# A change to a kernel

A Trainium2 kernel in raw Bass. Each change is traced through the code before it is run; then its result is given, and at the end why.

## The inputs

From the reference program:

~~~python
D_MODEL = 2048
BATCH = 1
SEQ = 256
DEPTH = 1
ATTN_WIDTH = D_MODEL // 2
CONV_WIDTH = D_MODEL - ATTN_WIDTH
D_MIX = ATTN_WIDTH + CONV_WIDTH
DIFF_HEAD_DIM = 64
N_DIFF_HEADS = ATTN_WIDTH // (2 * DIFF_HEAD_DIM)
CONV_KERNEL = 31
Q_BLOCK = 128
PEER_HEADS = 8
PEER_KEYS = 128
N_EXPERTS = PEER_KEYS * PEER_KEYS
PEER_TOPK = 16
PEER_KEY_DIM = 256
PEER_TOK_BLOCK = 64
EPS = 1e-6
IN_COLS = 3 * ATTN_WIDTH + 2 * CONV_WIDTH
kernel_name = "hybrid_diffattn_conformer_peer_block"
_drawn_inputs = setup_inputs
def setup_inputs(seed: int = 0) -> dict:
    key = jax.random.key(seed)
    ks = jax.random.split(key, 24)
    D = D_MODEL
    f32 = jnp.float32
    nrm = lambda k, shape, s: jax.random.normal(k, shape, f32) * s
    gain = lambda k, shape: 1.0 + nrm(k, shape, 0.05)
    return {
        "x": nrm(ks[0], (BATCH, SEQ, D), 1.0),
        "c": nrm(ks[1], (BATCH, D), 1.0),
        "w_ada": nrm(ks[2], (DEPTH, D, 6 * D), 0.2 * D ** -0.5),
        "b_ada": nrm(ks[3], (DEPTH, 6 * D), 0.01),
        "g_pre_mix": gain(ks[4], (DEPTH, D)),
        "g_post_mix": gain(ks[5], (DEPTH, D)),
        "g_pre_ffn": gain(ks[6], (DEPTH, D)),
        "g_post_ffn": gain(ks[7], (DEPTH, D)),
        "w_in": nrm(ks[8], (DEPTH, D, IN_COLS), D ** -0.5),
        "lambda_q1": nrm(ks[9], (DEPTH, DIFF_HEAD_DIM), 0.1),
        "lambda_k1": nrm(ks[10], (DEPTH, DIFF_HEAD_DIM), 0.1),
        "lambda_q2": nrm(ks[11], (DEPTH, DIFF_HEAD_DIM), 0.1),
        "lambda_k2": nrm(ks[12], (DEPTH, DIFF_HEAD_DIM), 0.1),
        "g_subln": gain(ks[13], (DEPTH, 2 * DIFF_HEAD_DIM)),
        "conv_w": nrm(ks[14], (DEPTH, CONV_KERNEL, CONV_WIDTH), CONV_KERNEL ** -0.5),
        "conv_b": nrm(ks[15], (DEPTH, CONV_WIDTH), 0.01),
        "conv_ln_g": gain(ks[16], (DEPTH, CONV_WIDTH)),
        "conv_ln_b": nrm(ks[17], (DEPTH, CONV_WIDTH), 0.01),
        "w_out": nrm(ks[18], (DEPTH, D_MIX, D), D_MIX ** -0.5),
        "peer_wq": nrm(ks[19], (DEPTH, D, PEER_HEADS * PEER_KEY_DIM), D ** -0.5),
        "peer_k1": nrm(ks[20], (DEPTH, PEER_KEYS, PEER_KEY_DIM // 2), (PEER_KEY_DIM // 2) ** -0.5),
        "peer_k2": nrm(ks[21], (DEPTH, PEER_KEYS, PEER_KEY_DIM // 2), (PEER_KEY_DIM // 2) ** -0.5),
        "peer_u": nrm(ks[22], (DEPTH, N_EXPERTS, D), D ** -0.5),
        "peer_v": nrm(ks[23], (DEPTH, N_EXPERTS, D), (PEER_HEADS * PEER_TOPK) ** -0.5),
    }
def setup_inputs(seed=0):
    import zlib
    import numpy as np
    out = dict(_drawn_inputs(seed))
    spreads = {}
    factors = {'g_pre_mix': 3.672,
     'g_post_mix': 4.355,
     'g_post_ffn': 8.0,
     'lambda_q1': 8.0,
     'lambda_k1': 8.0,
     'lambda_k2': 31.777,
     'g_subln': 5.113,
     'conv_b': 8.0,
     'conv_ln_g': 5.733,
     'conv_ln_b': 8.0,
     'lambda_q2': 2.778}
    for name, (base, spread) in spreads.items():
        noise = np.random.default_rng([zlib.crc32(name.encode()), seed]).standard_normal(out[name].shape)
        drawn = base * np.exp(spread * noise) if base else spread * noise
        out[name] = __import__('jax').numpy.asarray(drawn.astype(out[name].dtype))
    for name, factor in factors.items():
        out[name] = (out[name] * factor).astype(out[name].dtype)
    return out
~~~

## The kernel

This version passes the check below. Parts that the changes do not touch are left out, as marked.

~~~python
from contextlib import ExitStack
import math
import concourse.bass as bass
from concourse import mybir
P = 128
D = 2048
T = 256
TD = 192
TS = T - TD
SLICES = P // TS
KC = D // P
HEADS = 8
HEAD_DIM = 64
TAPS = 31
PAD = TAPS - 1
CONV_CHUNKS = 8
# ... lines 17 to 21 left out
SCALE = 1.0 / math.sqrt(HEAD_DIM)
SLOPES = [2.0 ** (-8.0 * (h + 1.0) / HEADS) for h in range(HEADS)]
# ... lines 24 to 29 left out
PAIRS = HEADS // 2
QK_BLOCKS = 4
SLOTS = 4
EXPERT_BLOCKS = KEYS
def at(i, step, first):
    return first if i is None else i * step + first
class Phase:
    def __init__(self, before, n, per, plain=()):
# ... lines 38 to 43 left out
        self.h_end = self.h + n * self.splits
        assert self.splits % 2 == 0
    def nth(self, j):
        return self.h + sum(k not in self.plain for k in range(j))
    def count(self, j, i, back=0):
        return at(i, self.splits, self.nth(j) + 1 - back)
PH_WQ = Phase(None, BLOCKS // 4, 8)
PH_UP = Phase(PH_WQ, EXPERT_BLOCKS // 32, 16)
PH_MID = Phase(PH_UP, EXPERT_BLOCKS // 32, 16, plain=(1, 3, 7, 9, 11, 15))
PH_ROUTE = Phase(PH_MID, EXPERT_BLOCKS // 16, 16)
PH_DOWN = Phase(PH_ROUTE, EXPERT_BLOCKS // 8, 16)
N_A, N_W = 5 * KC, 2 * KC + 6 * PAIRS
# ... lines 56 to 67 stand in the diff
B_END = B_UP + EXPERT_BLOCKS
GROUPS = EXPERT_BLOCKS // 4
TOKEN_GROUPS = TD // 4
ROWS = PEER_HEADS * TOPK // SLICES
USE_FIRST, MASK_FIRST, PUT_FIRST = (5, 7, 9, 11, 13, 15), (4, 6, 8, 10, 12, 14), (7, 9, 11, 13, 15, 15)
USE, MASK, PUT = (1, 4, 6, 9, 12, 14), (0, 3, 5, 8, 11, 13), (3, 6, 8, 11, 14, 15)
DOTS_MID_FIRST, DOTS_MID = tuple(range(8, 16)), (1, 2, 5, 6, 9, 10, 13, 14)
DOTS_ROUTE_FIRST = DOTS_ROUTE = (0, 1, 3, 4, 5, 6, 8, 9, 11, 12, 13, 14)
N_MID_FIRST, N_MID, N_ROUTE_FIRST, N_ROUTE = (len(h) // 2 for h in (DOTS_MID_FIRST, DOTS_MID, DOTS_ROUTE_FIRST,
                                                                   DOTS_ROUTE))
ROW_MID = N_MID_FIRST
ROW_ROUTE_FIRST = ROW_MID + N_MID * (PH_MID.n - 1)
# ... lines 80 to 88 left out
def build_block(nc, x, c, c_row, w_ada, w_gate_f, b_cols, g_cols, rows, w_front, lambdas, g_subln, conv_w,
                conv_vecs, peer_wq, peer_keys, peer_u, u_rows, peer_v, out):
    with ExitStack() as ctx:
        def sb(name, shape, dt=F32):
            return ctx.enter_context(nc.sbuf_tensor(name, shape, dt))
        def sem(name):
            return ctx.enter_context(nc.semaphore(name))
# ... lines 96 to 99 left out
        def region(start, *shape):
            n = int(math.prod(shape))
            v = big[:, start:start + n]
            if len(shape) == 2:
                v = v.rearrange("p (a b) -> p a b", b=shape[1])
            if len(shape) == 3:
                v = v.rearrange("p (a b c) -> p a b c", b=shape[1], c=shape[2])
            return v
# ... lines 108 to 113 left out
        upad = region(10240, CONV_CHUNKS, T + PAD)
        mix_junk = region(10240, D)
        convT = region(12528, CONV_CHUNKS, T)
        sig = region(14576, CONV_CHUNKS, T)
        conv_sq = region(14576, CONV_CHUNKS, T)
        yT = region(16624, HEADS, T)
        qk = region(18672, 2 * QK_BLOCKS, T)
        v_tok = region(20720, 2, 2, T)
        acc_last = region(18672, D)
        gate_in_ring = region(20736, 2, D)
        probs = region(21744, 2, 2, 384)
        aT = region(23280, 2, 384)
        distm = region(24048, 384)
        o_n = region(24432, 2, T)
        conv_wt = region(24944, CONV_CHUNKS, TAPS)
        conv_v = region(25192, 3, CONV_CHUNKS)
        lam_in = region(25216, 4, HEAD_DIM)
# ... lines 131 to 136 stand in the diff
        squares = region(8192, 8, 512)
        s_all = region(12288, 16, 2 * KEYS)
        rt = 0
        h_twice = region(8192, KC, P)
        h_tok = region(28672, D)
        acc = region(28672, D)
        f_second = region(12288, D)
        gate_f = region(4096, D)
        st = region(rt, 2, KEYS)
        st2 = region(rt + 256, 2, KEYS)
        cand = region(rt + 512, TOPK, TOPK)
        cand2 = region(rt + 768, TOPK * TOPK)
# ... lines 149 to 212 left out
        mod_first = [sem(f"mod_first{j}") for j in range(SLOTS)]
        mod_in = [sem(f"mod_in{j}") for j in range(SLOTS)]
        w_in = [sem(f"w_in{j}") for j in range(SLOTS)]
        mod_used, w_used = sem("mod_used"), sem("w_used")
        c_in, x_in, small_in, bias_in, last_bias_in = (sem("c_in"), sem("x_in"), sem("small_in"), sem("bias_in"),
                                                       sem("last_bias_in"))
        late_in, g_row_in = sem("late_in"), sem("g_row_in")
        hi_ready, lo_ready, split_used, ada_used = (sem("hi_ready"), sem("lo_ready"), sem("split_used"),
                                                    sem("ada_used"))
        gemm_evac = sem("gemm_evac")
        consts, pool = sem("consts"), sem("pool")
        vec, s_first = sem("vec"), sem("s_first")
        silu_c = sem("silu_c")
        x_sq, x_var, x_root, x_diag, xn_ready = (sem("x_sq"), sem("x_var"), sem("x_root"), sem("x_diag"),
                                                 sem("xn_ready"))
# ... lines 228 to 233 stand in the diff
        o_ready, o_ss, o_var, o_root, o_rcp = sem("o_ready"), sem("o_ss"), sem("o_var"), sem("o_root"), sem("o_rcp")
        on_ready, oT_ready, y_ready = sem("on_ready"), sem("oT_ready"), sem("y_ready")
        lam_dots, lam_e = sem("lam_dots"), sem("lam_e")
        chan_sum = sem("chan_sum")
        ln_sum, ln_mean, ln_cent, ln_sq, ln_var, ln_root, ln_n, z_ready = (
            sem("ln_sum"), sem("ln_mean"), sem("ln_cent"), sem("ln_sq"), sem("ln_var"), sem("ln_root"),
            sem("ln_n"), sem("z_ready"))
        gate_sum_ready, gate_made = sem("gate_sum_ready"), sem("gate_made")
        mix_first = sem("mix_first")
        mix_sq, mix_gated, m_var, m_root = sem("mix_sq"), sem("mix_gated"), sem("m_var"), sem("m_root")
        x2_ready, x2_sq, x2_var, x2_root, x2_diag = (sem("x2_ready"), sem("x2_sq"), sem("x2_var"),
# ... lines 245 to 272 left out
        N_SMALL, N_LATE = 4, 4
        block = ctx.enter_context(nc.Block())
        def mod_arrived(n):
            if n < A_GATE:
                return mod_first[n % SLOTS], 16 * (n // SLOTS + 1)
            return mod_in[n % SLOTS], 16 * ((n - A_GATE) // SLOTS + 1)
        def w_arrived(n):
            return w_in[n % SLOTS], 16 * (n // SLOTS + 1)
        @block.sync
        def _(sp):
            def bring(ph, i, w, block0=0, after=None):
                for n in range(ph.blocks):
                    block = ph.block + n
                    if block < RING // 2 and i is None:
                        sp.wait_ge(mod_used, N_A - SLOTS + block + 1)
# ... lines 288 to 298 left out
            def w_load(n):
                if n >= SLOTS:
                    sp.wait_ge(w_used, n - SLOTS + 1)
                sp.dma_start(w_slots[n % SLOTS], w_front[n]).then_inc(w_in[n % SLOTS], 16)
            for n in range(A_GATE):
                if n >= SLOTS:
                    sp.wait_ge(mod_used, n - SLOTS + 1)
                sp.dma_start(mod_slots[n % SLOTS], w_ada[n]).then_inc(mod_first[n % SLOTS], 16)
# ... lines 307 to 334 left out
            def gate_loads(j, i):
                u = j + PH_WQ.per * (i or 0)
                for g in [g for g in range(KC) if GATE_AT[g] == u]:
                    if g < 2:
                        sp.wait_ge(y_ready, PAIRS)
# ... lines 340 to 364 left out
        def _(gp):
            gp.memset(ones[:, :], 1.0).then_inc(consts, 1)
            gp.memset(ident[:, :], 0.0).then_inc(pool, 1)
            gp.wait_ge(pool, 1)
            gp.affine_select(out=ident[:, :], in_=ident[:, :], compare_op=ALU.not_equal, fill=1.0, base=0,
                             pattern=[[-1, P]], channel_multiplier=1).then_inc(consts, 1)
            gp.iota(iota[:, :], pattern=[[1, P]], base=0, channel_multiplier=0,
                    allow_small_or_imprecise_dtypes=True).then_inc(consts, 1)
            gp.iota(distm[:, 0:128], pattern=[[-1, 128]], base=0, channel_multiplier=1,
                    allow_small_or_imprecise_dtypes=True).then_inc(pool, 1)
            gp.iota(distm[:, 128:384], pattern=[[-1, 256]], base=128, channel_multiplier=1,
                    allow_small_or_imprecise_dtypes=True).then_inc(pool, 1)
            gp.wait_ge(pool, 3)
            gp.affine_select(out=distm[:, 0:128], in_=distm[:, 0:128], compare_op=ALU.is_ge, fill=FAR, base=0,
                             pattern=[[-1, 128]], channel_multiplier=1).then_inc(consts, 1)
            gp.affine_select(out=distm[:, 128:384], in_=distm[:, 128:384], compare_op=ALU.is_ge, fill=FAR,
                             base=128, pattern=[[-1, 256]], channel_multiplier=1).then_inc(consts, 1)
            gp.memset(upad[:, :, 0:PAD], 0.0).then_inc(consts, 1)
# ... lines 383 to 391 stand in the diff
            gp.dma_start(acc_last[0:1, :], rows[1:2, :]).then_inc(last_bias_in, 16)
            def gather(n, table, where, done):
                gp.indirect_dma_start(where, None, table, bass.IndirectOffsetOnAxis(ap=row_ix[:, n:n + 1], axis=0))\
                    .then_inc(done, 16)
            v_rows = peer_v.rearrange("b p d -> (b p) d")
            gp.wait_ge(gate_f_saved, 16)
            gp.wait_ge(row_ix_in, 32)
            for n in range(ROWS):
                if n >= 2:
                    gp.wait_ge(row_used, n - 1)
                gather(n, u_rows, got[n % 2], row_in[n % 2])
            for n in range(ROWS):
                if n < 2:
                    gp.wait_ge(row_used, ROWS - 1 + n)
                elif n < 4:
                    gp.wait_ge(split_used, PH_DOWN.s)
                    gp.wait_ge(at_made, 1)
                else:
                    gp.wait_ge(v_row_used, n - 3)
                gather(n, v_rows, got[n % 4], v_row_in[n % 4])
        @block.scalar
        def _(act):
# ... lines 414 to 429 left out
            act.dma_start(conv_wt, conv_w).then_inc(late_in, 16)
            act.dma_start(conv_v, conv_vecs).then_inc(late_in, 16)
            act.dma_start(keysT[:, 0, :], peer_keys[0]).then_inc(late_in, 16)
            act.dma_start(keysT[:, 1, :], peer_keys[1]).then_inc(late_in, 16)
            for b in range(8):
                act.wait_ge(xn_ready, b + 1)
                act.activation(hT[:, 2 * b:2 * b + 2, :].rearrange("p a b -> p (a b)"), ps[:, b, :], ACT.Copy)\
                    .then_inc(xn_put, 1)
            for k in range(KC):
                act.wait_ge(xn_put, k // 2 + 1)
                act.wait_ge(mod_made, k + 1)
                act.activation(hT[:, k, :], hT[:, k, :], ACT.Identity, bias=modc[:, 0, k:k + 1],
                               scale=modc[:, 1, k:k + 1]).then_inc(h_made_first, 1)
            for ch in range(CONV_CHUNKS):
                if ch < 6:
                    act.wait_ge(glu_done, ch // 2 + 1)
                else:
                    act.wait_ge(w_used, KC)
                act.activation(sig[:, ch, :], ps[:, 4 + ch // 2, (ch % 2) * T:(ch % 2 + 1) * T], ACT.Sigmoid)\
                    .then_inc(sig_ready, 1)
            def put_qk(p, j):
# ... lines 451 to 454 left out
                act.activation(qk[:, QK_BLOCKS * (p % 2) + j, :], ps[:, e % 2, 0:T], ACT.Copy).then_inc(qk_evac, 1)
            def put_v(p):
# ... lines 457 to 459 left out
                act.activation(v_tok[:, p % 2, :, :].rearrange("p a b -> p (a b)"), ps[:, 4, :], ACT.Copy)\
                    .then_inc(v_evac, 1)
            def exps(h):
                act.wait_ge(neg_max, h + 1)
                for m in range(2):
                    for qb, (a, b) in enumerate(((0, 128), (128, 384))):
                        done = act.activation(probs[:, h % 2, m, a:b], probs[:, h % 2, m, a:b], ACT.Exp,
                                              bias=mx[h % 2][:, 2 * m + qb:2 * m + qb + 1], scale=SCALE,
                                              accum_out=sums[h % 2][:, 2 * m + qb:2 * m + qb + 1])
                done.then_inc(exp_done, 1)
            def put_aT(h):
# ... lines 471 to 473 left out
                act.activation(aT[:, h % 2, :], ps[:, 6, 0:384], ACT.Copy).then_inc(aT_copied, 1)
# ... lines 475 to 481 left out
                                          accum_out=o_st[:, col:col + 1])
                done.then_inc(o_ss, 1)
            def head_norm(p):
                act.wait_ge(o_var, p + 1)
                act.activation(o_st[:, :], o_st[:, :], ACT.Sqrt).then_inc(o_root, 1)
                act.wait_ge(o_rcp, p + 1)
                for col in range(4):
                    done = act.activation(o_n[:, col // 2, (col % 2) * P:(col % 2 + 1) * P],
                                          ps[:, 7, col * P:(col + 1) * P], ACT.Copy, scale=o_st[:, col:col + 1])
                done.then_inc(on_ready, 1)
            def put_y(p):
# ... lines 493 to 501 stand in the diff
                put_qk(p, 1)
# ... lines 503 to 512 stand in the diff
                else:
# ... lines 514 to 519 stand in the diff
            act.wait_ge(ln_cent, 1)
            act.activation(conv_sq, convT, ACT.Square).then_inc(ln_sq, 1)
            head_squares(HEADS - 2)
            put_aT(HEADS - 1)
            act.wait_ge(ln_var, 1)
            act.activation(stat[:, 1, :], stat[:, 1, :], ACT.Sqrt).then_inc(ln_root, 1)
            for ch in range(CONV_CHUNKS):
                act.wait_ge(ln_n, 1 + ch // 4)
                act.activation(convT[:, ch, :], convT[:, ch, :], ACT.Silu, bias=conv_v[:, 2, ch:ch + 1],
                               scale=conv_v[:, 1, ch:ch + 1]).then_inc(z_ready, 1)
            head_squares(HEADS - 1)
            head_norm(PAIRS - 1)
            put_y(PAIRS - 1)
# ... lines 533 to 557 left out
            def hi(ph, j, i):
                if j in ph.plain:
                    return
                s, h = ph.s + j, ph.nth(j)
# ... lines 562 to 566 left out
                act.activation(w_hi[:, h % 2, :], raw[:, s % RING, :], ACT.Copy).then_inc(hi_ready, 1)
# ... lines 568 to 594 left out
            act.wait_ge(mod_used, N_A)
# ... lines 596 to 598 left out
            def high_chunk(k):
                act.wait_ge(turned, k + 1)
                act.activation(h_full[:, k, :], turned_chunk(k), ACT.Identity, bias=modc[:, 2, k:k + 1],
                               scale=modc[:, 3, k:k + 1]).then_inc(h_put, 1)
                act.wait_ge(h_put, k + 1)
                act.activation(a_hi[:, k, :], h_full[:, k, :], ACT.Copy).then_inc(h_hi, 1)
# ... lines 605 to 609 left out
            def put_q(blk):
                bank = (MIX_SECOND + MIX_FIRST)[blk // 2]
                act.activation(qT[:, blk, :], ps[:, bank, (blk % 2) * T:(blk % 2 + 1) * T], ACT.Copy)\
                    .then_inc(gemm_evac, 1)
            def copy_scores(k):
                n = (0, 1, 4, 5, 2, 3, 6, 7)[k]
                act.wait_ge(sc_ready, k + 1)
                act.activation(s_all[:, 2 * n:2 * n + 2, :],
                               ps[:, MIX_SECOND[k % 4], :].rearrange("p (a b) -> p a b", a=2), ACT.Copy)\
                    .then_inc(sc_copied, 1)
            act.activation(ident_r[:, :], ident[:, :], ACT.Copy).then_inc(ident_put, 1)
# ... lines 621 to 635 left out
            def put_low(b0, i, per):
                act.wait_ge(split_used, at(i, 2 * per, 2 * b0 + 2))
                act.activation(low[:, :], ps[:, b0 % 2, TD:2 * TD], ACT.Copy).then_inc(low_put, 1)
# ... lines 639 to 652 left out
            def put_weights(g, i):
                act.wait_ge(oh_used, at(i, 6, g + 1))
                act.activation(routed_by_token[:, bass.ds(at(i, 24, 4 * g), 4), :],
                               ps[:, 2 + g % 6, :].rearrange("p (a b) -> p a b", a=4), ACT.Copy).then_inc(w_evac, 1)
# ... lines 657 to 671 left out
            for j in range(PH_UP.per):
# ... lines 673 to 677 left out
                if j == 6:
                    for n in range(2):
                        act.activation(h_twice[:, :, n * TS:(n + 1) * TS], h_full[:, :, TD:T], ACT.Copy)\
# ... lines 681 to 684 left out
                if j == 14:
                    for g in range(4):
                        act.wait_ge(h_turned, g + 1)
                        act.activation(h_tok[:, g * 512:(g + 1) * 512], ps[:, 4 + g, :], ACT.Copy)\
# ... lines 689 to 722 left out
            def high_group(g, i, made):
                act.wait_ge(at_made, made)
                b = 4 * (g % 2)
                act.activation(a_down[:, b:b + 4, P:P + TD], routed_v[:, bass.ds(at(i, 8, 4 * g), 4), :], ACT.Copy)\
# ... lines 727 to 748 left out
            def put_second(b):
                act.wait_ge(split_used, PH_DOWN.s_end - 1 + b // 6)
                act.activation(f_second[:, (b - 4) * 512:(b - 3) * 512], ps[:, b, :], ACT.Copy).then_inc(f_put_act, 1)
# ... lines 752 to 775 left out
        def _(pe):
# ... lines 777 to 780 left out
            def product(ph, n, i, ahead=None):
# ... lines 782 to 786 left out
                for half in range(2):
# ... lines 788 to 800 left out
                    for k in range(UCH):
                        kc = half * UCH + k
                        done = pe.matmul(ps[:, b % 2, 0:2 * TD].rearrange("p (m t) -> p m t", m=2),
                                         w_hi[:, ph.nth(j) % 2, k * P:(k + 1) * P], a_pair[:, kc, :, 0:TD], start=kc == 0,
# ... lines 805 to 821 left out
            for k in range(KC):
# ... lines 823 to 825 left out
                for ch in range(CONV_CHUNKS):
                    for b in (ch, 8 + ch):
                        done = pe.matmul(ps[:, b // 2, (b % 2) * T:(b % 2 + 1) * T],
                                         w_slots[n % SLOTS][:, b * P:(b + 1) * P], hT[:, k, :],
                                         start=k == 0 and b % 2 == 0, stop=k == KC - 1, skip_group_check=True)
                    if k == KC - 1 and ch in (1, 3, 5):
                        done.then_inc(glu_done, 1)
                done.then_inc(w_used, 1)
            def qk_block(p, j):
                e, n = QK_BLOCKS * p + j, W_QKV + 6 * p + j
                if e < 2:
                    pe.wait_ge(glu_ready, 2 * e + 2)
# ... lines 838 to 840 left out
                for kc in range(KC):
                    done = pe.matmul(ps[:, e % 2, 0:T], w_slots[n % SLOTS][:, kc * P:(kc + 1) * P], hT[:, kc, :],
                                     start=kc == 0, stop=kc == KC - 1)
                done.then_inc(w_used, 1)
            def v_half(p, half):
                n = W_QKV + 6 * p + 4 + half
                pe.wait_ge(*w_arrived(n))
                for k in range(KC // 2):
                    kc = half * (KC // 2) + k
                    for tt in range(2):
                        done = pe.matmul(ps[:, 4, tt * T:(tt + 1) * T], hT[:, kc, tt * P:(tt + 1) * P],
                                         w_slots[n % SLOTS][:, k * T:(k + 1) * T],
# ... lines 853 to 894 left out
            for p in range(PAIRS):
# ... lines 896 to 908 left out
                else:
                    pe.wait_ge(glu_ready, CONV_CHUNKS)
# ... lines 911 to 919 left out
            def mixed(place):
                if 6 <= place < 14:
                    return convT[:, place - 6, :]
                return yT[:, place if place < 6 else place - 8, :]
            def mix_step(half, j, banks=range(4)):
                n = W_OUT + 8 * half + j
                pe.wait_ge(*w_arrived(n))
                for k in range(2):
# ... lines 928 to 930 left out
                    else:
                        pe.wait_ge(y_ready, j + 1 if j < 3 else PAIRS)
                    for bank in banks:
                        tt, cols = bank // 2, k * UNIT + (bank % 2) * 512
                        done = pe.matmul(ps[:, (MIX_FIRST, MIX_SECOND)[half][bank], :],
                                         mixed(place)[:, tt * P:(tt + 1) * P], w_slots[n % SLOTS][:, cols:cols + 512],
# ... lines 937 to 941 left out
            pe.wait_ge(qk_evac, QK_BLOCKS * PAIRS)
            pe.wait_ge(v_evac, PAIRS)
            mix_step(0, 0)
            turn_probs(HEADS - 2)
            pe.wait_ge(s_read, HEADS)
            over_channels(0)
            mix_step(0, 1)
            values(HEADS - 2)
            turn_probs(HEADS - 1)
            over_channels(1)
            mix_step(0, 2)
            values(HEADS - 1)
            mix_step(0, 3)
            mix_step(0, 4)
            turn_heads(PAIRS - 1)
# ... lines 957 to 960 left out
            pe.wait_ge(y_ready, PAIRS)
# ... lines 962 to 1022 left out
            for u in range(KC, 2 * KC):
                query_blocks(u)
                if u == 2 * KC - 6:
                    pe.wait_ge(gemm_evac, 8)
                    pe.wait_ge(late_in, 16 * N_LATE)
# ... lines 1028 to 1127 left out
        def _(dve):
# ... lines 1129 to 1135 left out
            def make_masks(g, i):
# ... lines 1137 to 1141 left out
                for t in range(4):
                    token = bass.ds(at(i, 24, 4 * g + t), 1)
                    done = dve.tensor_scalar(masks[:, 1, t, :], iota[:, :], sel_T[:, 1, token], sel_T[:, 2, token],
                                             ALU.is_equal, ALU.mult)
                done.then_inc(oh_ready, 1)
            def lo(ph, j, i):
# ... lines 1148 to 1150 left out
                s, h = ph.s + j, ph.nth(j)
# ... lines 1152 to 1159 left out
            def dots_at(j, i, halves, row0, per):
# ... lines 1161 to 1173 left out
                d = dve.tensor_tensor_reduce(got[buf][:, cols], got[buf][:, cols], h_tok[:, cols], 1.0, 0.0, ALU.mult,
                                             ALU.add, dots_now[:, n, half:half + 1])
                if half:
                    d.then_inc(row_used, 1)
                if j == halves[-1]:
                    many = len(halves) // 2
                    dve.wait_ge(row_used, at(i, per, first + many))
                    dve.tensor_tensor(dots[:, bass.ds(at(i, per, first), many)], dots_now[:, 0:many, 0],
                                      dots_now[:, 0:many, 1], ALU.add).then_inc(dots_put, 1)
            def gate_f_step(n):
# ... lines 1184 to 1189 left out
                dve.scalar_tensor_tensor(acc_last[:, half], gate_in_ring[:, g % 2, half], cT[:, g:g + 1],
                                         acc_last[:, half], ALU.mult, ALU.add).then_inc(ada_used, 1)
            def column_sum(nth):
                n, group, k = MOD_AT[nth], (nth // A_FFN) * 2 + nth % 2, (nth % A_FFN) // 2
                dve.wait_ge(*mod_arrived(n))
                dve.tensor_tensor_reduce(mod_slots[n % SLOTS], mod_slots[n % SLOTS], c_all, 1.0, 0.0, ALU.mult, ALU.add,
                                         macc[:, group, k:k + 1]).then_inc(mod_used, 1)
            def gate_step(k):
                n = MOD_AT[A_GATE + k]
                dve.wait_ge(*mod_arrived(n))
                if k == 0:
                    dve.wait_ge(bias_in, 16)
                else:
                    dve.wait_ge(mod_used, n)
                dve.scalar_tensor_tensor(acc_gate, mod_slots[n % SLOTS], cT[:, k:k + 1], acc_gate, ALU.mult, ALU.add)\
                    .then_inc(mod_used, 1)
            def column_sums(a, b):
                for nth in range(a, b):
                    column_sum(A_FFN + nth)
            dve.wait_ge(x_sq, 2)
            dve.tensor_scalar(x_st[:, :], x_st[:, :], 1.0 / D, EPS, ALU.mult, ALU.add).then_inc(x_var, 1)
# ... lines 1211 to 1213 left out
            for tt in range(2):
                dve.tensor_scalar(diag[:, tt, :], ident[:, :], x_st[:, tt:tt + 1], None, ALU.mult)\
                    .then_inc(x_diag, 1)
            dve.wait_ge(silu_c, 2)
            for k in range(KC):
                column_sum(2 * k)
                column_sum(2 * k + 1)
                if k == 0:
                    dve.wait_ge(small_in, 16 * N_SMALL)
                    for group in (1, 3):
                        link(dve.tensor_scalar(b_col[:, group, :], b_col[:, group, :], 1.0, None, ALU.add))
                if k == KC - 1:
                    for n in range(2):
                        link(dve.tensor_tensor(lam_in[:, 2 * n, :], lam_in[:, 2 * n, :], lam_in[:, 2 * n + 1, :],
                                               ALU.mult))
                        dve.tensor_reduce(lam_sum[:, n:n + 1], lam_in[:, 2 * n, :], AXX, ALU.add).then_inc(lam_dots, 1)
                    dve.tensor_scalar(gsub[:, :], gsub[:, :], 1.0 - LAMBDA_INIT, None, ALU.mult)
                dve.wait_ge(mod_used, 2 * k + 1)
                dve.tensor_scalar(modc[:, 0, k:k + 1], macc[:, 0, k:k + 1], b_col[:, 0, k:k + 1], None, ALU.add)
                dve.wait_ge(mod_used, 2 * k + 2)
                dve.tensor_scalar(modc[:, 1, k:k + 1], macc[:, 1, k:k + 1], b_col[:, 1, k:k + 1],
                                  g_col[:, 0, k:k + 1], ALU.add, ALU.mult).then_inc(mod_made, 1)
            def conv_taps(a, b):
                for step in range(a, b):
                    ch, j = 2 * (step // (2 * TAPS)) + step % 2, step % (2 * TAPS) // 2
                    if j == 0:
                        dve.tensor_scalar(convT[:, ch, :], upad[:, ch, 0:T], conv_wt[:, ch, 0:1],
                                          conv_v[:, 0, ch:ch + 1], ALU.mult, ALU.add).then_inc(tap, 1)
                    else:
                        dve.wait_ge(tap, step - 1)
                        dve.scalar_tensor_tensor(convT[:, ch, :], upad[:, ch, j:j + T], conv_wt[:, ch, j:j + 1],
                                                 convT[:, ch, :], ALU.mult, ALU.add).then_inc(tap, 1)
            s_read_m = (s_first, s_read)
            def head_scores(h):
                dve.wait_ge(s_ready, h + 1)
                if h >= 2:
                    dve.wait_ge(aT_ready, h - 1)
                for m in range(2):
                    dve.scalar_tensor_tensor(probs[:, h % 2, m, :], distm, -SLOPES[h] / SCALE,
                                             ps[:, 2 + m, 0:384], ALU.mult, ALU.add).then_inc(s_read_m[m], 1)
                for m in range(2):
                    dve.wait_ge(s_read_m[m], h + 1)
                    for qb, (a, b) in enumerate(((0, 128), (128, 384))):
                        done = dve.tensor_reduce(mx[h % 2][:, 2 * m + qb:2 * m + qb + 1], probs[:, h % 2, m, a:b],
                                                 AXX, ALU.max)
                link(done)
                dve.tensor_scalar(mx[h % 2], mx[h % 2], -SCALE, None, ALU.mult).then_inc(neg_max, 1)
            def head_combine(h):
                p, r = probs[:, h % 2], rcp[h % 2]
                dve.wait_ge(exp_done, h + 1)
                link(dve.reciprocal(r, sums[h % 2]))
                link(dve.tensor_scalar(r[:, 2:4], r[:, 2:4], neg_lam, None, ALU.mult))
                for qb, (a, b) in enumerate(((0, 128), (128, 384))):
                    done = dve.tensor_scalar(p[:, 1, a:b], p[:, 1, a:b], r[:, 2 + qb:3 + qb], None, ALU.mult)
                link(done)
                for qb, (a, b) in enumerate(((0, 128), (128, 384))):
                    done = dve.scalar_tensor_tensor(p[:, 0, a:b], p[:, 0, a:b], r[:, qb:qb + 1], p[:, 1, a:b],
                                                    ALU.mult, ALU.add)
                done.then_inc(a_ready, 1)
            def heads_variance(p):
                dve.wait_ge(o_ss, 2 * p + 2)
                dve.tensor_scalar(o_st[:, :], o_st[:, :], 1.0 / P, EPS, ALU.mult, ALU.add).then_inc(o_var, 1)
            def heads_scale(p):
                dve.wait_ge(o_root, p + 1)
                dve.reciprocal(o_st[:, :], o_st[:, :]).then_inc(o_rcp, 1)
            def sum_channels(src):
                dve.tensor_reduce(stat[:, 1, :], src.rearrange("p c t -> p t c"), AXX, ALU.add).then_inc(chan_sum, 1)
            for ch in range(CONV_CHUNKS):
                dve.wait_ge(sig_ready, ch + 1)
                dve.tensor_tensor(upad[:, ch, PAD:PAD + T], ps[:, ch // 2, (ch % 2) * T:(ch % 2 + 1) * T],
                                  sig[:, ch, :], ALU.mult).then_inc(glu_ready, 1)
            dve.wait_ge(glu_ready, CONV_CHUNKS)
            dve.wait_ge(late_in, 16 * N_LATE)
            conv_taps(0, 22)
            gate_step(0)
            conv_taps(22, 42)
            gate_step(1)
            conv_taps(42, 62)
            gate_step(2)
            column_sums(0, 1)
            head_scores(0)
            gate_step(3)
# ... lines 1296 to 1302 stand in the diff
                gate_step(g0)
                conv_taps(t0, t0 + 10)
                head_combine(2 * p - 1)
                conv_taps(t0 + 10, t0 + 24)
                gate_step(g0 + 1)
                column_sums(p, p + 1)
                heads_variance(p - 1)
                conv_taps(t0 + 24, t0 + 30)
                heads_scale(p - 1)
                conv_taps(t0 + 30, t0 + 46)
                gate_step(g0 + 2)
# ... lines 1314 to 1324 stand in the diff
            dve.wait_ge(ln_mean, 1)
            dve.tensor_tensor(convT, convT, bcast_t(stat[:, 0, :], 8), ALU.subtract).then_inc(ln_cent, 1)
# ... lines 1327 to 1355 stand in the diff
                dve.tensor_tensor(mg[:, n // 2, cols], ps[:, (MIX_FIRST, MIX_SECOND)[half][n], :], gate_row[:, cols],
                                  ALU.mult).then_inc(mix_gated, 1)
            dve.wait_ge(w_used, W_OUT + 8)
            for n in range(4):
# ... lines 1360 to 1366 stand in the diff
                else:
                    dve.wait_ge(mix_first, 1)
                gate_mix(1, 2 * tt)
                dve.wait_ge(mix_sq, 4 + 2 * tt + 1)
                gate_mix(1, 2 * tt + 1)
            def mod_columns():
                dve.wait_ge(mod_used, N_A)
                dve.tensor_tensor(modc[:, 2, :], macc[:, 2, :], b_col[:, 2, :], ALU.add)
                link(dve.tensor_tensor(modc[:, 3, :], macc[:, 3, :], b_col[:, 3, :], ALU.add))
                dve.tensor_tensor(modc[:, 3, :], modc[:, 3, :], g_col[:, 1, :], ALU.mult).then_inc(mod_f, 1)
            def wq_lo(u):
                lo(PH_WQ, u % PH_WQ.per, u // PH_WQ.per or None)
            def variance(st, done):
                dve.tensor_scalar(st, st, 1.0 / D, EPS, ALU.mult, ALU.add).then_inc(done, 1)
            def mix_scale(tt):
                dve.wait_ge(mix_sq, 6 + 2 * tt)
                link(dve.tensor_reduce(m_st[:, tt:tt + 1], m_ss[:, tt, :], AXX, ALU.add))
# ... lines 1384 to 1387 left out
            def residual(n):
                tt, half = n // 2, slice((n % 2) * UNIT, (n % 2 + 1) * UNIT)
                dve.scalar_tensor_tensor(x_tok[:, tt, half], mg[:, tt, half], m_st[:, tt:tt + 1],
                                         x_tok[:, tt, half], ALU.mult, ALU.add).then_inc(x2_ready, 1)
            def x2_variance(tt):
                dve.wait_ge(x2_sq, 2 * tt + 2)
                link(dve.tensor_tensor(x2_st[:, tt:tt + 1], x2_ss[:, tt, 0:1], x2_ss[:, tt, 1:2], ALU.add))
                variance(x2_st[:, tt:tt + 1], x2_var)
            def x2_diagonal(tt):
                dve.wait_ge(x2_root, tt + 1)
                link(dve.reciprocal(x2_st[:, tt:tt + 1], x2_st[:, tt:tt + 1]))
                dve.tensor_scalar(diag[:, tt, :], ident[:, :], x2_st[:, tt:tt + 1], None, ALU.mult)\
# ... lines 1400 to 1404 left out
            column_sums(2 * KC - 1, 2 * KC)
# ... lines 1406 to 1431 left out
            def experts(ph, q, i, base, row0):
                r = at(i, 2, q + row0)
                j0 = q * (ph.per // 2)
                step = [0]
                def chain(ins, before_max=False):
                    step[0] += 1
                    ins.then_inc(vec, 1)
                    dve.wait_ge(vec, at(i, 2 * CHAIN_STEPS, base + q * CHAIN_STEPS + step[0]))
# ... lines 1440 to 1472 left out
                chain(dve.tensor_tensor(cand, v16[:, 0, :].unsqueeze(2).to_broadcast([P, TOPK, TOPK]),
                                        v16[:, 1, None, :].to_broadcast([P, TOPK, TOPK]), ALU.add), True)
# ... lines 1475 to 1492 left out
                chain(dve.tensor_tensor(picks, picks, ix16f[:, :, None, :].to_broadcast([P, 2, TOPK, TOPK]),
                                        ALU.mult))
                chain(dve.tensor_reduce(idx[:, :, bass.ds(r, 1), :].rearrange("p m o n -> p m (o n)"), picks, AXX,
                                        ALU.add))
                assert step[0] == CHAIN_STEPS
            def gate_row_out():
                dve.wait_ge(gate_f_sum, 1)
                dve.wait_ge(g_row_in, 32)
                for g in range(4):
                    cols = slice(g * 512, (g + 1) * 512)
                    dve.tensor_tensor(gate_row[:, cols], ps[:, 4 + g, :], g_row[:, cols], ALU.mult)\
# ... lines 1504 to 1514 left out
            link(dve.scalar_tensor_tensor(expert_f, idx1[:, 0:PEER_HEADS, :], float(KEYS), idx2[:, 0:PEER_HEADS, :],
                                          ALU.mult, ALU.add))
# ... lines 1517 to 1522 left out
            link(dve.tensor_reduce(gate_sum, gates, AXX, ALU.add))
            link(dve.reciprocal(gate_sum, gate_sum))
            dve.tensor_tensor(gates, gates, gate_sum.unsqueeze(2).to_broadcast([P, 16, TOPK]), ALU.mult)\
# ... lines 1526 to 1536 left out
            def make_group(g, i, back):
                dve.wait_ge(gel_back[g % 2], back)
                dst = routed_v[:, bass.ds(at(i, 8, 4 * g), 4), :]
                dve.tensor_tensor(dst, dst, gel_in[g % 2], ALU.mult).then_inc(at_made, 1)
# ... lines 1541 to 1560 left out
            def add_row(m, i):
# ... lines 1562 to 1564 left out
                if i is None and n == 0:
                    d = dve.tensor_scalar(acc[:, cols], got[n][:, cols], row_act[:, 0:1], None, ALU.mult)
                else:
                    dve.wait_ge(v_row_used, at(i, 4, n))
                    d = dve.scalar_tensor_tensor(acc[:, cols], got[n][:, cols], row_act[:, bass.ds(at(i, 4, n), 1)],
                                                 acc[:, cols], ALU.mult, ALU.add)
# ... lines 1571 to 1575 left out
            dve.tensor_tensor(dst, dst, gel_first_in, ALU.mult).then_inc(at_made, 1)
# ... lines 1577 to 1581 left out
            dve.tensor_tensor(pair[:, TS:P], ident[:, 0:TS], ident[:, TS:P], ALU.add).then_inc(pair_made, 1)
            dve.wait_ge(row_gelu, 1)
            dve.wait_ge(row_gate_in, 16 * SLICES)
            link(dve.tensor_tensor(row_act[:, :], dots[:, :], row_gate[:, :], ALU.mult))
# ... lines 1586 to 1590 left out
            def f_gate(tt, g):
                cols = slice(g * 512, (g + 1) * 512)
                dve.wait_ge(f_sq, 4 * tt + g + 1)
                dve.tensor_tensor(ff_tok[:, tt, cols], ps[:, 4 * tt + g, :], gate_f[:, cols], ALU.mult)\
# ... lines 1595 to 1601 left out
            def f_variance(tt):
                dve.wait_ge(f_sq, 4 * tt + 4)
                link(dve.tensor_reduce(f_st[:, tt:tt + 1], f_ss[:, tt, :], AXX, ALU.add))
                dve.tensor_scalar(f_st[:, tt:tt + 1], f_st[:, tt:tt + 1], 1.0 / D, EPS, ALU.mult, ALU.add)\
                    .then_inc(f_var, 1)
            def finish_tile(tt):
# ... lines 1608 to 1610 left out
                for n in range(2):
                    half = slice(n * UNIT, (n + 1) * UNIT)
                    dve.scalar_tensor_tensor(ff_tok[:, tt, half], ff_tok[:, tt, half], f_st[:, tt:tt + 1],
                                             x_tok[:, tt, half], ALU.mult, ALU.add).then_inc(out_ready, 1)
# ... lines 1615 to 1623 left out
def kernel(x, c, w_ada, b_ada, g_pre_mix, g_post_mix, g_pre_ffn, g_post_ffn, w_in, lambda_q1, lambda_k1,
# ... lines 1625 to 1642 left out
    for p in range(PAIRS):
        v = w[:, D + p * T:D + (p + 1) * T].reshape(2, KC // 2, P, T).transpose(0, 2, 1, 3).reshape(2, P, D)
        qkv += [heads[2 * p], heads[2 * p + 1], heads[8 + 2 * p], heads[9 + 2 * p], v[0], v[1]]
    order = [0, 1, 2, 3, 4, 5] + [8 + k for k in range(CONV_CHUNKS)] + [6, 7]
# ... lines 1647 to 1650 left out
    arrays = {
# ... lines 1652 to 1654 left out
        "w_ada": np.concatenate([np.stack([by_column(0), by_column(1)], axis=1).reshape(2 * KC, P, D),
                                 ada[:, :, 2, :],
                                 np.stack([by_column(3), by_column(4)], axis=1).reshape(2 * KC, P, D)])[MOD_ORDER],
# ... lines 1658 to 1664 left out
        "conv_w": np.ascontiguousarray(np.asarray(conv_w)[0].T.reshape(CONV_CHUNKS, P, TAPS).transpose(1, 0, 2)),
# ... lines 1666 to 1679 left out
~~~

## The check

Each version is built for the chip and then run in the instruction-level simulator with its race detector on. The run must end, and the outputs must be finite and agree with the reference within bounds. A version can fail by a data race, a semaphore race, a deadlock, NaN or inf, wrong values, a read of memory that it has not written, or a refusal by the build. The simulator fills memory that was never written with NaN and refuses most reads of bytes that still belong to an earlier tile. The race detector takes semaphore waits and drains, with what follows from them, as order. Queue order serves between TensorE's matmuls and transposes, except in the row-tile case below; on another engine it does not order a compute instruction's write after an earlier compute instruction's read, whatever the distance. It also counts as data races, when nothing orders them, two engines on one PSUM bank and 32-partition quadrant, reads included; two matmuls from different row tiles of one tiling mode into one bank and quadrant; and two Pool instructions in which different Q7 cores both read or both write the same 16 partitions, the cores being counted from each operand's start partition. A wait on an engine's compute instruction covers its earlier compute instructions. Most reads of SBUF or PSUM bytes last written under another tensor's name are refused, padding included.

## Change 1, to the kernel above

~~~diff
--- before.py
+++ after.py
@@ -56,12 +56,21 @@
 W_QKV, W_OUT = KC, KC + 6 * PAIRS
 A_GATE, A_FFN = 2 * KC, 3 * KC
 MOD_ORDER = list(range(A_GATE))
-for p in range(PAIRS):
+for p in range(PAIRS - 1):
     MOD_ORDER += [A_GATE + 4 * p, A_GATE + 4 * p + 1] + [A_FFN + p] * (p > 0)
     MOD_ORDER += [A_GATE + 4 * p + 2] + [A_FFN + p] * (p == 0) + [A_GATE + 4 * p + 3]
+SUMS_LAST_PAIR = (2, 2, 2, 2, 2)
+FFN_AT_LAST = [PAIRS - 1 + sum(SUMS_LAST_PAIR[:n]) for n in range(len(SUMS_LAST_PAIR) + 1)]
+FFN_EARLY = FFN_AT_LAST[-1]
+MOD_ORDER += [A_GATE + 12] + [A_FFN + k for k in range(FFN_AT_LAST[0], FFN_AT_LAST[2])] + [A_GATE + 13]
+MOD_ORDER += [A_FFN + k for k in range(FFN_AT_LAST[2], FFN_AT_LAST[4])] + [A_GATE + 14]
+MOD_ORDER += [A_FFN + k for k in range(FFN_AT_LAST[4], FFN_EARLY)] + [A_GATE + 15]
 MOD_GATES = len(MOD_ORDER)
-MOD_ORDER += range(A_FFN + PAIRS, N_A)
+MOD_ORDER += range(A_FFN + FFN_EARLY, N_A)
 MOD_AT = {nth: n for n, nth in enumerate(MOD_ORDER)}
+DVE_CHUNKS = CONV_CHUNKS - 2
+TAPS_BEHIND = ((2, 4, 5, 5, 6) + (8, 9, 11, 11, 14) + (16, 17, 18, 20, 22) +
+               (24, 24, 24, 26, 26, 26, 26, 26, 28, 28, 28, 28, 28, 30))
 GATE_AT = [7, 7] + [min(2 * g + 8, g + 22) for g in range(2, KC)]
 MIX_FIRST, MIX_SECOND = (0, 1, 4, 5), (2, 3, 6, 7)
 B_UP = PH_UP.block
@@ -131,6 +140,7 @@
         stat = region(25472, 2, T)
         gate_row = region(25984, D)
         g_row = region(28032, D)
+        products = region(25984, 4, 2 * T)
         keysT = region(30080, 2, KEYS)
         diag = region(30464, 2, P)
         ff_tok = region(18432, 2, D)
@@ -228,6 +238,7 @@
         xn_put = sem("xn_put")
         mod_made, h_made_first = sem("mod_made"), sem("h_made_first")
         glu_done, sig_ready, glu_ready, tap = sem("glu_done"), sem("sig_ready"), sem("glu_ready"), sem("tap")
+        tap_product, tap_added = sem("tap_product"), sem("tap_added")
         qk_evac, v_evac = sem("qk_evac"), sem("v_evac")
         s_ready, s_read, neg_max, exp_done = sem("s_ready"), sem("s_read"), sem("neg_max"), sem("exp_done")
         a_ready, aT_ready, aT_copied = sem("a_ready"), sem("aT_ready"), sem("aT_copied")
@@ -383,9 +394,19 @@
             gp.memset(acc_gate, 0.0).then_inc(pool, 1)
             gp.wait_ge(pool, 4)
             gp.dma_start(acc_gate[0:1, :], rows[0:1, :]).then_inc(bias_in, 16)
+            last_chans = convT[:, DVE_CHUNKS:CONV_CHUNKS, :].rearrange("p a b -> p (a b)")
+            def add_tap(j):
+                gp.wait_ge(tap_product, 2 * (j + 1))
+                if j > 1:
+                    gp.wait_ge(tap_added, j - 1)
+                gp.tensor_tensor(last_chans, last_chans, products[:, j % 4, :], ALU.add).then_inc(tap_added, 1)
             for n in range(A_GATE, N_A):
                 gp.wait_ge(mod_used, max(A_GATE, n - SLOTS + 1))
                 gp.dma_start(mod_slots[n % SLOTS], w_ada[n]).then_inc(mod_in[n % SLOTS], 16)
+                nth = n - A_GATE - SLOTS
+                if 0 <= nth < len(TAPS_BEHIND):
+                    for j in range(TAPS_BEHIND[nth - 1] if nth else 0, TAPS_BEHIND[nth]):
+                        add_tap(j + 1)
             gp.wait_ge(y_ready, PAIRS)
             gp.memset(acc_last, 0.0).then_inc(pool, 1)
             gp.wait_ge(pool, 5)
@@ -493,9 +514,27 @@
                 act.wait_ge(oT_ready, p + 1)
                 act.activation(yT[:, 2 * p:2 * p + 2, :].rearrange("p a b -> p (a b)"), ps[:, 6, :], ACT.Copy,
                                scale=gsub[:, 0:1]).then_inc(y_ready, 1)
+            def tap_products(j):
+                if j == 0:
+                    act.wait_ge(glu_ready, CONV_CHUNKS)
+                    act.wait_ge(late_in, 16 * N_LATE)
+                if j >= 5:
+                    act.wait_ge(tap_added, j - 4)
+                for n in range(2):
+                    ch = DVE_CHUNKS + n
+                    if j == 0:
+                        act.activation(convT[:, ch, :], upad[:, ch, 0:T], ACT.Identity, bias=conv_v[:, 0, ch:ch + 1],
+                                       scale=conv_wt[:, ch, 0:1]).then_inc(tap_product, 1)
+                    else:
+                        act.activation(products[:, j % 4, n * T:(n + 1) * T], upad[:, ch, j:j + T], ACT.Copy,
+                                       scale=conv_wt[:, ch, j:j + 1]).then_inc(tap_product, 1)
+            def two_taps(m):
+                for j in range(2 * m, min(2 * m + 2, TAPS)):
+                    tap_products(j)
             act.dma_start(g_row, rows[2, :].partition_broadcast(P)).then_inc(g_row_in, 16)
             for p in range(PAIRS):
                 put_qk(p, 0)
+                two_taps(4 * p)
                 if p:
                     put_aT(2 * p - 2)
                     exps(2 * p - 1)
@@ -503,10 +542,12 @@
                 if p:
                     head_squares(2 * p - 2)
                     put_aT(2 * p - 1)
+                two_taps(4 * p + 1)
                 put_qk(p, 2)
                 if p:
                     head_squares(2 * p - 1)
                     head_norm(p - 1)
+                two_taps(4 * p + 2)
                 put_qk(p, 3)
                 if p:
                     put_y(p - 1)
@@ -514,6 +555,7 @@
                     act.wait_ge(lam_dots, 2)
                     act.activation(lam_exp, lam_sum, ACT.Exp).then_inc(lam_e, 1)
                 exps(2 * p)
+                two_taps(4 * p + 3)
                 put_v(p)
             exps(HEADS - 1)
             put_aT(HEADS - 2)
@@ -1296,7 +1338,7 @@
             dve.wait_ge(lam_e, 1)
             link(dve.tensor_tensor(neg_lam, lam_exp[:, 1:2], lam_exp[:, 0:1], ALU.subtract))
             link(dve.tensor_scalar(neg_lam, neg_lam, -LAMBDA_INIT, None, ALU.add))
-            for p in range(1, PAIRS):
+            for p in range(1, PAIRS - 1):
                 t0, g0 = 2 * TAPS * p, 4 * p
                 head_combine(2 * p - 2)
                 head_scores(2 * p - 1)
@@ -1314,11 +1356,29 @@
                 conv_taps(t0 + 46, t0 + 62)
                 head_scores(2 * p)
                 gate_step(g0 + 3)
+            def sums_last_pair(n):
+                column_sums(FFN_AT_LAST[n], FFN_AT_LAST[n + 1])
+            head_combine(HEADS - 4)
+            head_scores(HEADS - 3)
+            gate_step(12)
+            sums_last_pair(0)
+            head_combine(HEADS - 3)
+            sums_last_pair(1)
+            gate_step(13)
+            heads_variance(PAIRS - 2)
+            sums_last_pair(2)
+            heads_scale(PAIRS - 2)
+            sums_last_pair(3)
+            gate_step(14)
+            sums_last_pair(4)
+            head_scores(HEADS - 2)
+            gate_step(15)
             head_combine(HEADS - 2)
             head_scores(HEADS - 1)
-            dve.wait_ge(tap, TAPS * CONV_CHUNKS)
+            dve.wait_ge(tap, TAPS * DVE_CHUNKS)
+            dve.wait_ge(tap_added, TAPS - 1)
             sum_channels(convT)
-            column_sums(4, 5)
+            column_sums(13, 14)
             dve.wait_ge(ln_sum, 1)
             dve.tensor_scalar(stat[:, 0, :], ps[:, 2, 0:T], 1.0 / (P * CONV_CHUNKS), None, ALU.mult)\
                 .then_inc(ln_mean, 1)
@@ -1327,29 +1387,29 @@
             head_combine(HEADS - 1)
             dve.wait_ge(ln_sq, 1)
             sum_channels(conv_sq)
-            column_sums(5, 7)
+            column_sums(14, 16)
             dve.wait_ge(ln_sum, 2)
             dve.tensor_scalar(stat[:, 1, :], ps[:, 3, 0:T], 1.0 / (P * CONV_CHUNKS), EPS, ALU.mult, ALU.add)\
                 .then_inc(ln_var, 1)
-            column_sums(7, 8)
+            column_sums(16, 17)
             dve.wait_ge(ln_root, 1)
             link(dve.reciprocal(stat[:, 1, :], stat[:, 1, :]))
             dve.wait_ge(ln_cent, 1)
             for half in range(2):
                 chans = convT[:, 4 * half:4 * half + 4, :]
                 dve.tensor_tensor(chans, chans, bcast_t(stat[:, 1, :], 4), ALU.mult).then_inc(ln_n, 1)
-            column_sums(8, 11)
+            column_sums(17, 20)
             heads_variance(PAIRS - 1)
-            column_sums(11, 12)
+            column_sums(20, 21)
             heads_scale(PAIRS - 1)
-            column_sums(12, 19)
+            column_sums(21, 26)
             dve.wait_ge(gate_sum_ready, 1)
             dve.wait_ge(g_row_in, 16)
             for g in range(4):
                 cols = slice(g * 512, (g + 1) * 512)
                 dve.tensor_tensor(gate_row[:, cols], ps[:, MIX_SECOND[g], :], g_row[:, cols], ALU.mult)\
                     .then_inc(gate_made, 1)
-            column_sums(19, 22)
+            column_sums(26, 29)
             dve.wait_ge(gate_made, 4)
             def gate_mix(half, n):
                 cols = slice(half * UNIT + n % 2 * 512, half * UNIT + (n % 2 + 1) * 512)
@@ -1360,7 +1420,7 @@
                 if n >= 2:
                     dve.wait_ge(mix_sq, n - 1)
                 gate_mix(0, n)
-            column_sums(22, 2 * KC - 1)
+            column_sums(29, 2 * KC - 1)
             def gate_tile(tt):
                 if tt:
                     dve.wait_ge(w_used, N_W)
~~~

### Trace

1. Hunks, in order.
   - `MOD_ORDER`: last-pair load order rewritten, with `FFN_AT_LAST`, `FFN_EARLY`, `DVE_CHUNKS`=6 and `TAPS_BEHIND`.
   - `products`: new view, words 25984 to 28032 of `big`, four slots of 512 words.
   - Semaphores `tap_product`, `tap_added`.
   - Pool: `add_tap` inside the `w_ada` load loop, writing `convT` channels 6 and 7.
   - Scalar: `tap_products`, `two_taps` inserted four times per pair.
   - Vector: pair loop stops at 2, last pair written out without conv taps, new waits, `column_sums` ranges moved.

2. Load order. Gates are G, FFN columns F, positions from 32. Pair 0 is G0 G1 G2 F0 G3 (32–36); pair 1 is 37–41; pair 2 is 42–46. `FFN_AT_LAST` is [3,5,7,9,11,13], so the tail is G12 at 47, F3–F6 at 48–51, G13 at 52, F7–F10 at 53–56, G14 at 57, F11–F12 at 58–59, G15 at 60, then F13–F31 at 61–79. Vector executes gate 12, sums 3–4, 5–6, gate 13, 7–8, 9–10, gate 14, 11–12, gate 15: the same order. The later ranges 13–14, 14–16, 16–17, 17–20, 20–21, 21–26, 26–29, 29–31 and the old 31–32 are contiguous. Every column is summed once, and each `gate_step` wait `mod_used >= n` is met by the preceding n steps. `MOD_GATES` becomes 61, the count after gate 15; its use is left out.

3. Conv coverage. Vector now runs steps 0 to 185, and `2 * (step // 62) + step % 2` gives channels 0–5. `tap` ends at 186 = 31·6, the new wait. Scalar m runs 0..15, so j covers 0..30. Pool adds 1..30: `TAPS_BEHIND` has 5+5+5+14=29 entries ending in 30, and nth reaches 43, past the last index 28. `tap_added` ends at 30 = `TAPS - 1`. Tap 0 carries the bias as the Vector form did. The sum is the same up to rounding order.

4. Product slots. Is a slot overwritten before Pool has read it? j=1,2,3,4 fill slots 1,2,3,0. j=5 refills slot 1 after `tap_added >= 1`, which is add 1. j=17 waits for 13, the same slot; j=30 waits for 26, the same slot. Pool add j waits for `2 * (j + 1)`: add 1 waits for 4, so both tap-0 writes of `convT` and both products have completed. Add j>1 waits for `tap_added >= j - 1`, ordering the in-place accumulation. Each semaphore has one incrementing engine. All operands are fp32 SBUF over the same 128 partitions, so the Trainium skill's bar on GpSimd touching PSUM does not arise, and its non-barrier between Q7 cores is covered by the wait.

5. Reads of `upad` on Scalar. j=0 waits for `glu_ready` 8 and `late_in`. The pad columns are written by Pool's memset. Does Scalar know of it? Vector reads the same pad in `conv_taps(0, 22)`, and Vector lines 1214 to 1295 are printed without a `consts` wait. Any order Vector has must therefore precede its `glu_ready` increments or come through `late_in`; Scalar inherits both. The wait itself is in left-out lines.

6. Later reuse of those bytes. `mix_junk` covers 10240–12288, while `upad` channel 6 starts at 11956. Scalar's reads increment `tap_product`, Pool waits, Vector waits for `tap_added` 30 before `sum_channels` and `ln_cent`, and Scalar waits for `ln_cent`. A later write is therefore ordered. `gate_row` overlays `products` exactly; Vector writes it after the `tap_added` wait, so Pool's reads and Scalar's writes are both done. `g_row` starts at 28032, clear of it.
   An earlier occupant of 25984 could only be in left-out views; among the printed ones `stat` ends at 25984. `c_all` cannot lie there, because `gate_row` is written before the last column sums. `acc_gate` is defined in left-out lines, so its place is not shown.

7. Deadlock. At trip nth Pool waits for load 32+nth to be used, issues load 36+nth, then adds through `TAPS_BEHIND[nth]`. Can that add wait on Scalar work that needs a later load?
   - nth 0: through 2, from `two_taps(1)`, which needs only `glu_ready` and PE blocks.
   - nth 4: through 6, after `exps(0)`; head_scores(0) precedes G3 at 36, already used.
   - nth 7: through 11, after `put_aT(1)`; head_combine(1) precedes load 38, and 39 is used.
   - nth 9: through 14, after `head_norm(0)` and `exps(2)`; both Vector parts precede load 41, used.
   - nth 12: through 18 needs head_combine(3), before 43; 44 is used. nth 13: through 20 needs heads_scale(1), before 45. nth 14: through 22 needs head_scores(4), before 46.
   - nth 18: through 26 needs head_combine(5), before 50, used. nth 23: through 28 needs heads_scale(2), before 55, used. nth 28: through 30 needs head_scores(6), before 60, used.
   No trip asks for a load not yet issued.

8. The opposite wait: Scalar j waits for add j-4, so Pool must have reached the trip that allows it.
   - j=7 needs add 3, nth 1. j=9 needs 5, nth 2.
   - j=11 needs 7, nth 5, load 37 used: head_scores(1) is before it, and `exps(1)` has already waited on that.
   - j=15 needs 11, nth 7, load 39: after head_combine(1), waited by `put_aT(1)`.
   - j=16 needs 12, nth 9, load 41: after head_scores(2), waited by `exps(2)`.
   - j=19 needs 15, nth 10, load 42: after head_scores(3), waited by `exps(3)`.
   - j=23 needs 19, nth 13, load 45: after heads_scale(1), waited by `head_norm(1)`.
   - j=25 needs 21, nth 14, load 46: after head_scores(4), waited by `exps(4)`.
   - j=27 needs 23, nth 15, load 47; j=29 needs 25, nth 18, load 50, after head_combine(5), waited by `put_aT(5)`.
   The Vector work in question is always behind a point Scalar has passed, so no cycle closes.

9. Removed taps in the last pair: did their waits order anything else? `rcp` is rewritten in head_combine(7); head_scores(7) waits for `aT_ready` 6, which follows the previous reader head_combine(5) through PE. `mx` is rewritten in head_scores(7) after head_combine(5) waited for `exp_done` 6. Scores 6 wait for `aT_ready` 5 before writing `probs`. `heads_scale(2)` waits for `o_root` 3. None relied on `tap`. A PE use of `tap` is not printed.

10. Legality. `ACT.Copy` with a [P,1] `scale` and `ACT.Identity` with pointer bias and scale fit the Trainium skill's ACTIVATE form `func(scale * in + bias)`. No PSUM bank is newly touched; semaphore growth is two.

11. Weighing. No count, slot or wait comes out wrong. The riskiest new access is Scalar's refill of `products[:, j % 4]` against Pool's read; `act.wait_ge(tap_added, j - 4)` closes it. The remaining doubt is an unseen occupant of words 25984–28032. The forecast is a pass.

Verdict before the run: it passes the check (chance of passing: 85 in 100).

### Result

The version passed the check. It also gave the right result on a Trainium2 chip.

## Why change 1 passed

A near version was refused by the build:

~~~text
ValueError: I-804: Engine Pool is invalid for TensorScalarPtr instruction. Must be DVE. A scalar_tensor_tensor runs only on the Vector engine (DVE), and the compiler refuses the program. Use nc.vector.scalar_tensor_tensor
  line 1720, in kernel: build_block(nc, out=out, **aps)
  line 373, in build_block: @block.gpsimd
  line 413, in _: pool_taps(min(nth * TAPS_PER_LOAD, 2 * TAPS), min((nth + 1) * TAPS_PER_LOAD, 2 * TAPS))
  line 403, in pool_taps: gp.scalar_tensor_tensor(convT[:, ch, :], upad[:, ch, j:j + T], conv_wt[:, ch, j:j + 1],
~~~

From that version to this one (the hunks that bear on the fault; 4 others are left out):

~~~diff
--- before.py
+++ after.py
@@ -70,5 +70,6 @@
 MOD_AT = {nth: n for n, nth in enumerate(MOD_ORDER)}
 DVE_CHUNKS = CONV_CHUNKS - 2
-TAPS_PER_LOAD = 5
+TAPS_BEHIND = ((2, 4, 5, 5, 6) + (8, 9, 11, 11, 14) + (16, 17, 18, 20, 22) +
+               (24, 24, 24, 26, 26, 26, 26, 26, 28, 28, 28, 28, 28, 30))
 GATE_AT = [7, 7] + [min(2 * g + 8, g + 22) for g in range(2, KC)]
 MIX_FIRST, MIX_SECOND = (0, 1, 4, 5), (2, 3, 6, 7)
@@ -140,4 +141,5 @@
         gate_row = region(25984, D)
         g_row = region(28032, D)
+        products = region(25984, 4, 2 * T)
         keysT = region(30080, 2, KEYS)
         diag = region(30464, 2, P)
@@ -393,23 +395,17 @@
             gp.wait_ge(pool, 4)
             gp.dma_start(acc_gate[0:1, :], rows[0:1, :]).then_inc(bias_in, 16)
-            def pool_taps(a, b):
-                for step in range(a, b):
-                    ch, j = DVE_CHUNKS + step % 2, step // 2
-                    if j == 0:
-                        gp.tensor_scalar(convT[:, ch, :], upad[:, ch, 0:T], conv_wt[:, ch, 0:1],
-                                         conv_v[:, 0, ch:ch + 1], ALU.mult, ALU.add).then_inc(pool_tap, 1)
-                    else:
-                        gp.wait_ge(pool_tap, step - 1)
-                        gp.scalar_tensor_tensor(convT[:, ch, :], upad[:, ch, j:j + T], conv_wt[:, ch, j:j + 1],
-                                                convT[:, ch, :], ALU.mult, ALU.add).then_inc(pool_tap, 1)
+            last_chans = convT[:, DVE_CHUNKS:CONV_CHUNKS, :].rearrange("p a b -> p (a b)")
+            def add_tap(j):
+                gp.wait_ge(tap_product, 2 * (j + 1))
+                if j > 1:
+                    gp.wait_ge(tap_added, j - 1)
+                gp.tensor_tensor(last_chans, last_chans, products[:, j % 4, :], ALU.add).then_inc(tap_added, 1)
             for n in range(A_GATE, N_A):
                 gp.wait_ge(mod_used, max(A_GATE, n - SLOTS + 1))
                 gp.dma_start(mod_slots[n % SLOTS], w_ada[n]).then_inc(mod_in[n % SLOTS], 16)
                 nth = n - A_GATE - SLOTS
-                if nth == 0:
-                    gp.wait_ge(glu_ready, CONV_CHUNKS)
-                    gp.wait_ge(late_in, 16 * N_LATE)
-                if nth >= 0:
-                    pool_taps(min(nth * TAPS_PER_LOAD, 2 * TAPS), min((nth + 1) * TAPS_PER_LOAD, 2 * TAPS))
+                if 0 <= nth < len(TAPS_BEHIND):
+                    for j in range(TAPS_BEHIND[nth - 1] if nth else 0, TAPS_BEHIND[nth]):
+                        add_tap(j + 1)
             gp.wait_ge(y_ready, PAIRS)
             gp.memset(acc_last, 0.0).then_inc(pool, 1)
@@ -519,7 +515,25 @@
                 act.activation(yT[:, 2 * p:2 * p + 2, :].rearrange("p a b -> p (a b)"), ps[:, 6, :], ACT.Copy,
                                scale=gsub[:, 0:1]).then_inc(y_ready, 1)
+            def tap_products(j):
+                if j == 0:
+                    act.wait_ge(glu_ready, CONV_CHUNKS)
+                    act.wait_ge(late_in, 16 * N_LATE)
+                if j >= 5:
+                    act.wait_ge(tap_added, j - 4)
+                for n in range(2):
+                    ch = DVE_CHUNKS + n
+                    if j == 0:
+                        act.activation(convT[:, ch, :], upad[:, ch, 0:T], ACT.Identity, bias=conv_v[:, 0, ch:ch + 1],
+                                       scale=conv_wt[:, ch, 0:1]).then_inc(tap_product, 1)
+                    else:
+                        act.activation(products[:, j % 4, n * T:(n + 1) * T], upad[:, ch, j:j + T], ACT.Copy,
+                                       scale=conv_wt[:, ch, j:j + 1]).then_inc(tap_product, 1)
+            def two_taps(m):
+                for j in range(2 * m, min(2 * m + 2, TAPS)):
+                    tap_products(j)
             act.dma_start(g_row, rows[2, :].partition_broadcast(P)).then_inc(g_row_in, 16)
             for p in range(PAIRS):
                 put_qk(p, 0)
+                two_taps(4 * p)
                 if p:
                     put_aT(2 * p - 2)
~~~

The near version had Pool do each later tap with `gp.scalar_tensor_tensor(convT[:, ch, :], ...)`. The build refused it: TensorScalarPtr on Pool is invalid, "Must be DVE". That rule comes from the message.

Here Scalar makes the scaled tap with `ACT.Copy` and `scale=conv_wt[:, ch, j:j + 1]`, and Pool only adds: `gp.tensor_tensor(last_chans, last_chans, products[:, j % 4, :], ALU.add)`. The Trainium skill describes a `TENSOR_TENSOR` add on GPSIMD, and `scale` as a per-partition pointer operand of ACTIVATE.

The split makes a two-way handshake, which could break in two ways.

- **Slot reuse:** `act.wait_ge(tap_added, j - 4)` holds product j until the add that read its slot is done. `gp.wait_ge(tap_product, 2 * (j + 1))` holds the add until both halves exist. `gp.wait_ge(tap_added, j - 1)` orders the in-place sums.
- **Deadlock:** Pool also issues the `w_ada` loads, so `TAPS_BEHIND` must not ask for a tap whose product needs a later load. At nth 28 it asks for add 30. That product follows `exps(6)`, and `head_scores(6)` precedes load 60, already used.

Without either guard the kernel would likely race or hang (not run).

The trace in hindsight. The forecast was right. Steps 4, 7 and 8 decide it: the slot distances 5/1, 17/13 and 30/26, the trips of `TAPS_BEHIND` and the reverse waits all recount correctly. 

One gap: step 10 tests only the Scalar instructions, and step 4 only Pool's operands and memory. Neither asks whether Pool may run the instruction itself, which is what the near version's refusal turned on.

Step 5 (the pad's memset order), step 6 (other occupants of 25984 to 28032, the place of `acc_gate`) and step 9 (a PE use of `tap`) rested on left-out lines. The pass settles them for the simulator's check; the correct chip run shows only a right result there.

To carry over. When Vector work moves to Pool, check that Pool accepts that instruction, not only its operands: here `scalar_tensor_tensor` was refused and the product moved to Scalar. If Pool also issues loads, trace each new wait against the loads that its producer needs.
